# A change to a kernel

A Trainium2 kernel in raw Bass. Each change is traced through the code before it is run; then its result is given, and at the end why.

## The inputs

From the reference program:

~~~python
D_MODEL = 2048
BATCH = 1
SEQ = 512
DEPTH = 1
CHUNK = 64
MIX_WIDTH = D_MODEL
RET_WIDTH = MIX_WIDTH // 2
LRU_WIDTH = MIX_WIDTH - RET_WIDTH
RET_HEADS = 8
RET_HEAD_DIM = RET_WIDTH // RET_HEADS
LRU_BLOCKS = 8
LRU_BLOCK_DIM = LRU_WIDTH // LRU_BLOCKS
CONV_WIDTH = 4
LRU_C = 8.0
ROPE_BASE = 10000.0
PEER_HEADS = 8
PEER_QUERY_DIM = 256
PEER_HALF = PEER_QUERY_DIM // 2
N_KEYS = 128
N_EXPERTS = N_KEYS * N_KEYS
PEER_TOPK = 16
PEER_TOKEN_BLOCK = 128
IN_COLS = 4 * RET_WIDTH + 2 * LRU_WIDTH
DN_ALPHA = (2.0 * DEPTH) ** 0.25
DN_BETA = (8.0 * DEPTH) ** -0.25
LN_EPS = 1e-5
GN_EPS = 1e-6
kernel_name = "hybrid_retention_rglru_peer_deepnorm"
~~~

The reference program's inputs, by name, type and shape:

~~~text
x: float32 [1, 512, 2048]
positions: int32 [1, 512]
w_in: float32 [1, 2048, 6144]
w_out: float32 [1, 2048, 2048]
conv_w: float32 [1, 4, 1024]
conv_b: float32 [1, 1024]
w_ra: float32 [1, 8, 128, 128]
b_ra: float32 [1, 1024]
w_ri: float32 [1, 8, 128, 128]
b_ri: float32 [1, 1024]
lru_lambda: float32 [1, 1024]
ln1_g: float32 [1, 2048]
ln1_b: float32 [1, 2048]
w_pq: float32 [1, 2048, 2048]
sub_keys: float32 [1, 8, 2, 128, 128]
peer_u: float32 [1, 16384, 2048]
peer_v: float32 [1, 16384, 2048]
ln2_g: float32 [1, 2048]
ln2_b: float32 [1, 2048]
~~~

## The kernel

This version passes the check below. Parts that the changes do not touch are left out, as marked.

~~~python
from contextlib import ExitStack
import concourse.bass as bass
from concourse import mybir
F32 = mybir.dt.float32
I32 = mybir.dt.int32
U32 = mybir.dt.uint32
ALU = mybir.AluOpType
ACT = mybir.ActivationFunctionType
AX = mybir.AxisListType
P = 128
SEQ = 512
D = 2048
TT = SEQ // P
KT = D // P
HEADS = 8
CHUNK = 64
K = 16
NKEYS = 128
NW = 4
BANK = 512
COLS = 512
NG = 8
NG1 = 4
EXPERTS = NKEYS * NKEYS
CHUNKS = EXPERTS // COLS
DENSE = TT - 1
ALPHA = 2.0 ** 0.25
LN_EPS = 1e-5
GN_EPS = 1e-6
LRU_C = 8.0
NEG = -3.0e38
ROUND = 1.5 * 2.0 ** 23
U_VG, U_LRU, U_QK, U_OUT, U_PQ, U_PEER = 0, 16, 32, 48, 64, 80
U_END = U_PEER + NW * CHUNKS
def two_pi_parts():
    import math
    parts, rest = [], 2 * math.pi
    for n in range(4):
        step = 2.0 ** (-9 - 12 * n)
        part = float(int(rest / step)) * step if n < 3 else rest
        parts.append(part)
        rest -= part
    return parts
def build(nc, x_tok, x_t, positions, w_units, u_units, gate_w, chan, sub_t, ln1_t, ln_rows, peer_u, peer_v,
          ident_c, decay_c, freq_c, iota_c, base_c, out):
    ctx = ExitStack()
    with ctx:
        def sb(name, shape, dt=F32):
            return ctx.enter_context(nc.sbuf_tensor(name, shape, dt))
        def sem(name):
            return ctx.enter_context(nc.semaphore(name))
        big = sb("big", [P, KT * SEQ + 2 * NKEYS])
        vg = sb("vg", [P, TT, D])
        ring = sb("ring", [P, NG, D])
        h_tok = sb("h_tok", [P, TT, D])
        rows = sb("rows", [P, 2, D])
        work = sb("work", [P, 10 * BANK])
        mid = sb("mid", [P, 4 * BANK])
        ident = sb("ident", [P, P])
        iota = sb("iota", [P, K])
        chan_sb = sb("chan_sb", [P, 8, HEADS])
        c8 = sb("c8", [P, HEADS])
        small = sb("small", [P, 128])
        topk = sb("topk", [P, 200])
        freq = sb("freq", [P, 1])
        base = sb("base", [P, TT * HEADS + 1])
        ln1_col = sb("ln1_col", [P, 2, KT])
        xT = big[:, 0:KT * SEQ].rearrange("p (k t) -> p k t", k=KT)
        keys = big[:, :].rearrange("p (g n) -> p g n", n=2 * NKEYS)
        keys_by_unit = big[:, 0:KT * SEQ].rearrange("p (t m n) -> p t m n", t=TT, n=NKEYS)
        hT = vg[:, :, :].rearrange("p t d -> p (t d)").rearrange("p (k t) -> p k t", k=KT)
        mixT = ring[:, 0:4, :].rearrange("p s d -> p (s d)").rearrange("p (k t) -> p k t", k=KT)
        wslot = [ring[:, NG - NW + s, :] for s in range(NW)]
        decay = rows[:, :, :].rearrange("p a d -> p (a d)").rearrange("p (h t) -> p h t", h=HEADS)
        w = [work[:, n * BANK:(n + 1) * BANK] for n in range(10)]
        cosT, sinT = mid[:, 0:BANK], mid[:, BANK:2 * BANK]
        sub_sb = mid[:, :].rearrange("p (n k) -> p n k", k=NKEYS)
        wgate = mid[:, 2 * BANK:3 * BANK].rearrange("p (b a n) -> p b a n", b=2, a=2)
        xc = [w[0], w[1]]
        rgate, igate, a_t, th, gelu_gr, den, s_in, hscan = w[2], w[3], w[4], w[5], w[6], w[7], w[8], w[9]
        qT, kT, rot = [w[0], w[1]], [w[2], w[3]], [w[4], w[5]]
        probs = work[:, 6 * BANK:10 * BANK].rearrange("p (i t) -> p i t", i=TT)
        normed = mid[:, 2 * BANK:3 * BANK].rearrange("p (c e) -> p c e", c=TT)
        qpT = [w[0], w[1]]
        score_st = work[:, 0:3072].rearrange("p (b t e) -> p b t e", b=2, t=DENSE)
        s_cp, s_low = work[:, 3072:3328], work[:, 3328:3456]
        cand, cand_low = work[:, 3456:3712], work[:, 3712:3968]
        eidx = work[:, 3968:4496].bitcast(U32)
        vidx = work[:, 4496:5024].bitcast(U32)
        gates = mid[:, 768:1296]
        acc0 = rows[:, 0, :]
        rows2 = vg[:, 0:2, :]
        pick = mid[:, 0:256].rearrange("p (k j) -> p k j", j=K)
        pick2 = mid[:, 256:512].rearrange("p (k j) -> p k j", j=K)
        act_u = mid[:, 512:544].rearrange("p (b j) -> p b j", b=2)
        act_g = mid[:, 544:560]
        wgt = mid[:, 560:576]
        eidx_st = mid[:, 576:608].bitcast(U32).rearrange("p (b j) -> p b j", b=2)
        vidx_st = mid[:, 608:640].bitcast(U32).rearrange("p (b j) -> p b j", b=2)
        v1, v2 = topk[:, 0:16], topk[:, 16:32]
        i1, i2, ci = topk[:, 32:48].bitcast(U32), topk[:, 48:64].bitcast(U32), topk[:, 64:80].bitcast(U32)
        i1f, i2f = topk[:, 80:96], topk[:, 96:112]
        vs = topk[:, 112:128]
        c1, c2 = topk[:, 128:144].bitcast(U32), topk[:, 144:160].bitcast(U32)
        cf, e1 = topk[:, 160:176], topk[:, 176:192]
        ssum, rsum = topk[:, 192:193], topk[:, 193:194]
        stats = small[:, 0:96].rearrange("p (t c s) -> p t c s", t=TT, c=4)
        mv = small[:, 96:104].rearrange("p (t s) -> p t s", t=TT)
        sd, rstd = small[:, 104:108], small[:, 108:112]
        lam = [small[:, 8 * n:8 * n + 8] for n in range(8)]
        ang, turns, hi_turns, prod = w[2], w[3], w[4], w[5]
        pos_i = work[:, 3072:3584].bitcast(I32)
        psum = ctx.enter_context(nc.psum_tensor("psum", [P, 8, BANK], F32))
        def bank(n):
            return psum[:, n, :]
        x_landed = [sem(f"x_landed{n}") for n in range(4)]
        w_landed = [sem(f"w_landed{n}") for n in range(NW)]
        consts_landed = sem("consts_landed")
        decay_landed = sem("decay_landed")
        tok_landed = sem("tok_landed")
# ... lines 121 to 125 left out
        vg_bank_done = sem("vg_bank_done")
        vg_bank_free = sem("vg_bank_free")
# ... lines 128 to 154 left out
        keys_copied = sem("keys_copied")
        exp_in = sem("exp_in")
        exp_out = sem("exp_out")
        g_landed = [sem(f"g_landed{n}") for n in range(NG)]
        slot_seen_free = sem("slot_seen_free")
        u_used = sem("u_used")
        v_used = sem("v_used")
        gelu_out = sem("gelu_out")
        score_bank_done = sem("score_bank_done")
        score_copied = sem("score_copied")
        score_stored = [sem("score_stored0"), sem("score_stored1")]
        staged = sem("staged")
        val_landed = [sem("val_landed0"), sem("val_landed1")]
        wgt_ready = sem("wgt_ready")
        y_ready = sem("y_ready")
        y_stored = sem("y_stored")
        products = nc.dram_tensor("products", (DENSE * P * EXPERTS, 1), F32, kind="Internal").ap()
        products_v = products.rearrange("(t p e) a -> p t (e a)", t=DENSE, e=EXPERTS)
        out_v = out.rearrange("b (t p) d -> (b t) p d", p=P)
        block = ctx.enter_context(nc.Block())
        @block.sync
        def _(sp):
            for s in range(NW):
                sp.dma_start(xT[:, 4 * s:4 * s + 4, :], x_t[s]).then_inc(x_landed[s], 16)
                sp.dma_start(wslot[s], w_units[s]).then_inc(w_landed[s], 16)
            with sp.Fori(1, U_PEER // NW) as r:
# ... lines 181 to 187 left out
            sp.wait_ge(y_ready, 1)
            sp.dma_start(out_v[0], acc0).then_inc(y_stored, 16)
            with sp.Fori(1, TT) as t:
                sp.wait_ge(y_ready, t + 1)
                sp.dma_start(out_v[t], h_tok[:, bass.ds(t, 1), :].rearrange("p a d -> p (a d)")
                             ).then_inc(y_stored, 16)
            sp.wait_ge(y_stored, 16 * TT)
        @block.scalar
        def _(act):
            act.dma_start(chan_sb[:, :, :], chan).then_inc(consts_landed, 16)
            act.dma_start(freq[:, :], freq_c).then_inc(consts_landed, 16)
            act.dma_start(pos_i, positions.partition_broadcast(P)).then_inc(consts_landed, 16)
            act.dma_start(ident[:, :], ident_c).then_inc(consts_landed, 16)
            act.dma_start(iota[:, :], iota_c).then_inc(consts_landed, 16)
            act.dma_start(ln1_col[:, :, :], ln1_t).then_inc(consts_landed, 16)
            act.dma_start(base[:, :], base_c).then_inc(consts_landed, 16)
            act.dma_start(decay, decay_c).then_inc(decay_landed, 16)
            act.dma_start(h_tok[:, :, :], x_tok).then_inc(tok_landed, 16)
            act.wait_ge(lam_ready, 1)
            act.activation(lam[2], lam[1], ACT.Exp, scale=-1.0).then_inc(lam_ready, 1)
            act.wait_ge(trig_ready, 1)
            act.activation(sinT, sinT, ACT.Sin).then_inc(sin_done, 1)
            act.activation(cosT, cosT, ACT.Sin).then_inc(sin_done, 1)
            act.sem_inc(vg_bank_free, TT)
            for g in range(4):
                for t in range(TT):
                    act.wait_ge(vg_bank_done, TT * g + t + 1)
                    act.activation(vg[:, t, g * COLS:(g + 1) * COLS], bank(t),
                                   ACT.Copy if g < 2 else ACT.Silu).then_inc(vg_bank_free, 1)
            def lru(g, p):
                act.wait_ge(gates_mm, g + 1)
                if not isinstance(g, int) or g >= 1:
                    act.wait_ge(lru_done, g)
                act.activation(rgate, bank(4 * p + 2), ACT.Sigmoid, bias=chan_sb[:, 5, bass.ds(g, 1)])
                act.activation(igate, bank(4 * p + 3), ACT.Sigmoid, bias=chan_sb[:, 6, bass.ds(g, 1)])
                act.drain()
                act.activation(a_t, rgate, ACT.Exp, scale=c8[:, bass.ds(g, 1)])
                act.activation(th, rgate, ACT.Tanh, scale=c8[:, bass.ds(g, 1)]).then_inc(lru_act, 1)
                act.wait_ge(units_done, U_LRU + 2 * g + 2)
                act.activation(gelu_gr, bank(4 * p + 1), ACT.Gelu_apprx_tanh).then_inc(lru_act, 1)
# ... lines 228 to 248 left out
            def peer_q(n, p):
                act.wait_ge(units_done, U_PQ + n + 1)
                if not isinstance(n, int) or n >= 2:
                    act.wait_ge(key_mm, n - 1)
                act.activation(qpT[p], bank(p), ACT.Copy).then_inc(qp_copied, 1)
            def peer_s(n, p):
                act.wait_ge(key_mm, n + 1)
                act.activation(keys_by_unit[:, :, bass.ds(n, 1), :].rearrange("p t a n -> p t (a n)"),
                               bank(2 + p).rearrange("p (t n) -> p t n", t=TT),
                               ACT.Copy).then_inc(keys_copied, 1)
            for n in range(4):
                peer_q(n, n % 2)
                if n:
                    peer_s(n - 1, (n - 1) % 2)
            with act.Fori(1, 4) as r:
                for m in range(4):
                    peer_q(4 * r + m, m % 2)
                    peer_s(4 * r + m - 1, (m - 1) % 2)
            peer_s(15, 1)
            def softmax(g):
                act.wait_ge(exp_in, g + 1)
                act.activation(e1, cf, ACT.Exp, accum_out=ssum).then_inc(exp_out, 1)
            def chunk(c, b, first):
                if not first:
                    act.wait_ge(score_stored[b], 8 * (c - b))
                for t in range(DENSE):
                    act.wait_ge(score_bank_done, DENSE * c + t + 1)
                    act.activation(score_st[:, b, t, :], bank(DENSE * b + t), ACT.Copy).then_inc(score_copied, 1)
                act.wait_ge(score_copied, DENSE * (c + 1) + 2 * DENSE)
                act.dma_start(products_v[:, :, bass.ds(c * COLS, COLS)], score_st[:, b, :, :]
                              ).then_inc(score_stored[b], 16)
            def sparse_group(h, first):
                act.wait_ge(u_used, h * K + K)
                act.activation(act_g, act_u[:, 0, :], ACT.Gelu_apprx_tanh).then_inc(gelu_out, 1)
                softmax(4 * h + 1)
                chunk(4 * h, 0, first)
                chunk(4 * h + 1, 1, first)
                for n in (2, 3, 4):
                    softmax(4 * h + n)
                chunk(4 * h + 2, 0, False)
                chunk(4 * h + 3, 1, False)
            act.sem_inc(score_copied, 2 * DENSE)
            softmax(0)
            sparse_group(0, True)
            with act.Fori(1, HEADS) as h:
                sparse_group(h, False)
            act.wait_ge(units_done, U_END)
            act.dma_start(rows2, ln_rows[2:4].partition_broadcast(P)).then_inc(rows2_landed, 16)
            def ln2_sd(t):
                act.wait_ge(var_ready, HEADS + 2 + t)
                act.activation(sd[:, 0:1], sd[:, 0:1], ACT.Sqrt).then_inc(sd_ready, 1)
# ... lines 300 to 309 left out
        def _(pool):
            for p in range(2):
                pool.dma_start(wgate[:, p, :, :], gate_w[p]).then_inc(gate_landed[p], 16)
            with pool.Fori(1, HEADS // 2) as r:
                for p in range(2):
                    pool.wait_ge(gates_mm, 2 * r + p - 1)
                    pool.dma_start(wgate[:, p, :, :], gate_w[2 * r + p]).then_inc(gate_landed[p], 16)
            def gather(dst, table, idx, landed):
                pool.sem_inc(slot_seen_free, 1)
                pool.indirect_dma_start(dst, None, table, bass.IndirectOffsetOnAxis(idx, 0)
                                        ).then_inc(landed, 16)
            with pool.Fori(0, HEADS) as g:
                pool.wait_ge(staged, g + 1)
                for j in range(K):
                    s = j % NG1
                    if j >= NG1:
                        pool.wait_ge(u_used, K * g + j - NG1 + 1)
                    gather(ring[:, s, :], peer_u, eidx_st[:, 0, j:j + 1], g_landed[s])
                for j in range(K):
                    s = j % NG1
                    if j < NG1:
                        pool.wait_ge(u_used, K * g + K - NG1 + j + 1)
                    else:
                        pool.wait_ge(v_used, K * g + j - NG1 + 1)
                    gather(ring[:, s, :], peer_v, eidx_st[:, 0, j:j + 1], g_landed[s])
            for b in range(2):
                pool.wait_ge(score_stored[b], 16 * CHUNKS // 2)
            pool.wait_ge(units_done, U_END)
            with pool.Fori(HEADS // 2, TT * HEADS // 2) as r:
                for par in range(2):
                    g = 2 * r + par
                    pool.wait_ge(staged, g + 1)
                    for j in range(K):
                        gather(act_u[:, par, j:j + 1], products, vidx_st[:, par, j:j + 1], val_landed[par])
                    for j in range(K):
                        s = j % NG
                        pool.wait_ge(v_used, K * g + j - NG + 1)
                        gather(ring[:, s, :], peer_v, eidx_st[:, par, j:j + 1], g_landed[s])
        @block.vector
        def _(dve):
            dve.wait_ge(consts_landed, 16 * 7)
            lam_in = chan_sb[:, 7, :]
            dve.scalar_tensor_tensor(out=lam[1], in0=lam_in, scalar=-1.0, in1=lam_in, op0=ALU.mult, op1=ALU.max).then_inc(lam_ready, 1)
            dve.wait_ge(lam_ready, 2)
            dve.tensor_scalar(lam[3], lam[2], 2.0, None, ALU.add)
# ... lines 355 to 400 left out
            dve.drain()
            dve.tensor_scalar(cosT, prod, -1.0, 1.5707963267948966, ALU.mult, ALU.add).then_inc(trig_ready, 1)
            dve.wait_ge(sin_done, 2)
            def conv(g, p):
                dve.wait_ge(units_done, U_LRU + 2 * g + 1)
                src = bank(4 * p)
                def tap(n):
                    return chan_sb[:, n, bass.ds(g, 1)]
                dve.tensor_scalar(xc[p], src, tap(3), tap(4), ALU.mult, ALU.add)
                for back in range(1, 4):
                    dve.drain()
                    last = dve.scalar_tensor_tensor(out=xc[p][:, back:SEQ], in0=src[:, 0:SEQ - back],
                                                    scalar=tap(3 - back), in1=xc[p][:, back:SEQ],
                                                    op0=ALU.mult, op1=ALU.add)
                last.then_inc(conv_done, 1)
# ... lines 416 to 442 left out
            lru(HEADS - 1, 1)
            def rotate(src, dst, done):
                dve.tensor_tensor(rot[0], src, cosT, ALU.mult)
                dve.tensor_tensor(rot[1][0:64], src[64:128], sinT[64:128], ALU.mult)
                dve.tensor_tensor(rot[1][64:128], src[0:64], sinT[0:64], ALU.mult)
                dve.drain()
                dve.tensor_tensor(dst, rot[0], rot[1], ALU.add).then_inc(done, 1)
                dve.drain()
            def rotate_q(h, p):
                dve.wait_ge(units_done, U_QK + 2 * h + 1)
                rotate(bank(p), qT[p], rot_q)
            def rotate_k(h, p):
                dve.wait_ge(units_done, U_QK + 2 * h + 2)
                rotate(bank(2 + p), kT[p], rot_k)
            def mask(h):
                for i in range(TT):
                    n = SEQ - P * i
                    dve.wait_ge(scores_mm, TT * h + i + 1)
                    dve.tensor_tensor(probs[:, i, 0:n], bank(4 + i % 2)[:, 0:n],
                                      decay[:, bass.ds(h, 1), 0:n].rearrange("p a t -> p (a t)"),
                                      ALU.mult).then_inc(masked, 1)
            def group_norm(h, p):
# ... lines 465 to 471 left out
                dve.drain()
                dve.tensor_scalar(sd, mv[:, :, 1], GN_EPS, None, ALU.add).then_inc(var_ready, 1)
                dve.wait_ge(sd_ready, h + 1)
                dve.reciprocal(rstd, sd)
# ... lines 476 to 482 left out
                dve.drain()
            dve.wait_ge(decay_landed, 16)
            rotate_q(0, 0)
            rotate_k(0, 0)
# ... lines 487 to 499 left out
            for h in range(HEADS):
                dve.wait_ge(ret_tr, h + 1)
                dve.tensor_copy(mixT[:, h, :], bank(4 + h % 3)).then_inc(ret_copied, 1)
            dve.wait_ge(tok_landed, 16)
            with dve.Fori(0, 4) as c:
                for t in range(TT):
                    dve.wait_ge(mix_bank_done, TT * c + t + 1)
                    cols = h_tok[:, t, bass.ds(c * COLS, COLS)]
                    dve.scalar_tensor_tensor(out=cols, in0=cols, scalar=ALPHA, in1=bank(t), op0=ALU.mult,
                                             op1=ALU.add).then_inc(mix_added, 1)
                    dve.drain()
                    dve.bn_stats(stats[:, t, bass.ds(c, 1), :].rearrange("p a s -> p (a s)"), cols)
# ... lines 512 to 514 left out
            dve.drain()
            dve.tensor_scalar(sd, mv[:, :, 1], LN_EPS, None, ALU.add).then_inc(var_ready, 1)
            dve.wait_ge(sd_ready, HEADS + 1)
            dve.reciprocal(rstd, sd)
            dve.drain()
            for t in range(TT):
                dve.tensor_scalar(h_tok[:, t, :], h_tok[:, t, :], mv[:, t, 0:1], rstd[:, t:t + 1],
                                  ALU.subtract, ALU.mult).then_inc(ln1_normed, 1)
            dve.wait_ge(rows_landed, 16)
            dve.wait_ge(h_tr, KT)
            for t in range(TT):
                dve.drain()
                dve.tensor_tensor(h_tok[:, t, :], h_tok[:, t, :], rows[:, 0, :], ALU.mult)
                dve.drain()
                dve.tensor_tensor(h_tok[:, t, :], h_tok[:, t, :], rows[:, 1, :], ALU.add)
            dve.drain()
            def top16(vals, idx, src, low):
                dve.max(vals[:, 0:8], src)
                dve.drain()
                dve.max_index(idx[:, 0:8], vals[:, 0:8], src)
                dve.match_replace(low, vals[:, 0:8], src, NEG)
                dve.drain()
                dve.max(vals[:, 8:16], low)
                dve.drain()
                dve.max_index(idx[:, 8:16], vals[:, 8:16], low)
                dve.drain()
            def over_j(ap):
                return ap.rearrange("p (k a) -> p k a", a=1).broadcast_to([P, K, K])
            def over_k(ap):
                return ap.rearrange("p (a j) -> p a j", a=1).broadcast_to([P, K, K])
            def choose(g):
                dve.tensor_copy(s_cp, keys[:, bass.ds(g, 1), :].rearrange("p a n -> p (a n)"))
                dve.drain()
                top16(v1, i1, s_cp[:, 0:NKEYS], s_low)
                top16(v2, i2, s_cp[:, NKEYS:2 * NKEYS], s_low)
                dve.tensor_tensor(cand.rearrange("p (k j) -> p k j", j=K), over_j(v1), over_k(v2), ALU.add)
                dve.tensor_copy(i1f, i1)
                dve.tensor_copy(i2f, i2)
                dve.drain()
                top16(vs, ci, cand, cand_low)
                dve.tensor_scalar(c1, ci, 4, None, ALU.logical_shift_right)
                dve.tensor_scalar(c2, ci, 15, None, ALU.bitwise_and)
                dve.drain()
                dve.tensor_copy(cf, c1)
                dve.drain()
                dve.tensor_tensor(pick, over_j(cf), over_k(iota[:, :]), ALU.is_equal)
                dve.drain()
                dve.tensor_tensor(pick2, pick, over_k(i1f), ALU.mult)
                dve.drain()
                dve.tensor_reduce(e1, pick2, AX.X, ALU.add)
                dve.tensor_copy(cf, c2)
                dve.drain()
                dve.tensor_tensor(pick, over_j(cf), over_k(iota[:, :]), ALU.is_equal)
                dve.drain()
                dve.tensor_tensor(pick2, pick, over_k(i2f), ALU.mult)
                dve.drain()
                dve.tensor_reduce(cf, pick2, AX.X, ALU.add)
                dve.drain()
                span = bass.ds(g * K, K)
                dve.scalar_tensor_tensor(out=e1, in0=e1, scalar=float(NKEYS), in1=cf, op0=ALU.mult,
                                         op1=ALU.add)
                dve.drain()
                dve.tensor_copy(eidx[:, span], e1)
                dve.tensor_scalar(vidx[:, span], e1, base[:, bass.ds(g, 1)], None, ALU.add)
                dve.drain()
                dve.tensor_scalar(cf, vs, vs[:, 0:1], None, ALU.subtract).then_inc(exp_in, 1)
                dve.wait_ge(exp_out, g + 1)
                dve.reciprocal(rsum, ssum)
                dve.drain()
                dve.tensor_scalar(gates[:, span], e1, rsum, None, ALU.mult)
                dve.drain()
            dve.wait_ge(keys_copied, 2 * HEADS)
            dve.memset(keys[:, TT * HEADS, :], 0.0)
            dve.drain()
            choose(0)
            dve.tensor_scalar(acc0, h_tok[:, 0, :], ALPHA, None, ALU.mult)
            dve.drain()
            def stage(g, par):
                dve.tensor_copy(vidx_st[:, par, :], vidx[:, bass.ds(g * K, K)])
                dve.tensor_copy(eidx_st[:, par, :], eidx[:, bass.ds(g * K, K)])
                dve.drain().then_inc(staged, 1)
            def weigh(g):
                dve.wait_ge(gelu_out, g + 1)
                dve.tensor_tensor(wgt, act_g, gates[:, bass.ds(g * K, K)], ALU.mult).then_inc(wgt_ready, 1)
                dve.wait_ge(wgt_ready, g + 1)
            def add_rows(g, acc, slots, landed):
                for j in range(K):
                    s = j % slots
                    dve.wait_ge(g_landed[s], landed(s, j // slots))
                    if j:
                        dve.wait_ge(v_used, K * g + j)
                    dve.scalar_tensor_tensor(out=acc, in0=ring[:, s, :], scalar=wgt[:, j:j + 1], in1=acc,
                                             op0=ALU.mult, op1=ALU.add).then_inc(v_used, 1)
                dve.wait_ge(v_used, K * g + K)
            def second_ln(t, acc):
                for c in range(4):
                    dve.bn_stats(stats[:, 0, c, :], acc[:, c * BANK:(c + 1) * BANK])
                dve.drain()
                dve.bn_aggr(mv[:, 0, :], stats[:, 0, :, :])
                dve.drain()
                dve.tensor_scalar(sd[:, 0:1], mv[:, 0, 1:2], LN_EPS, None, ALU.add).then_inc(var_ready, 1)
                dve.wait_ge(sd_ready, HEADS + 2 + t)
                dve.reciprocal(rstd[:, 0:1], sd[:, 0:1])
                dve.drain()
                dve.tensor_scalar(acc, acc, mv[:, 0, 0:1], rstd[:, 0:1], ALU.subtract, ALU.mult)
                dve.drain()
                dve.tensor_tensor(acc, acc, rows2[:, 0, :], ALU.mult)
                dve.drain()
                dve.tensor_tensor(acc, acc, rows2[:, 1, :], ALU.add).then_inc(y_ready, 1)
            with dve.Fori(0, HEADS) as g:
                stage(g, 0)
                for j in range(K):
                    s = j % NG1
                    dve.wait_ge(g_landed[s], 16 * (8 * g + j // NG1 + 1))
                    dve.scalar_tensor_tensor(out=ring[:, s, :], in0=ring[:, s, :], scalar=1.0,
                                             in1=h_tok[:, 0, :], op0=ALU.mult, op1=ALU.mult,
                                             accum_out=act_u[:, 0, j:j + 1]).then_inc(u_used, 1)
                choose(4 * g + 1)
                weigh(g)
                add_rows(g, acc0, NG1, lambda s, n: 16 * (8 * g + 4 + n + 1))
                for n in (2, 3, 4):
                    choose(4 * g + n)
            stage(HEADS, 0)
            dve.wait_ge(rows2_landed, 16)
            second_ln(0, acc0)
            with dve.Fori(1, TT) as t:
                acc = h_tok[:, bass.ds(t, 1), :].rearrange("p a d -> p (a d)")
                dve.tensor_scalar(acc, acc, ALPHA, None, ALU.mult)
                dve.drain()
                with dve.Fori(0, HEADS // 2) as hp:
                    for par in range(2):
                        g = t * HEADS + 2 * hp + par
                        stage(g + 1, 1 - par)
                        weigh(g)
                        add_rows(g, acc, NG, lambda s, n: (16 * 8 * HEADS if s < NG1 else 0)
# ... lines 650 to 652 left out
        def _(pe):
            def stationary_unit(dst, slot, source, wait=None):
                wt = wslot[slot].rearrange("p (k n) -> p k n", n=P)
                for k in range(KT):
                    if wait is not None:
                        pe.wait_ge(wait, k + 1)
                    mm = pe.matmul(dst, wt[:, k, :], source[:, k, :], start=(k == 0), stop=(k == KT - 1))
                mm.then_inc(units_done, 1)
            def moving_group(c, source, order, first_unit, done, freed, extra=None):
                for q in range(4):
                    pe.wait_ge(w_landed[q], 16 * (first_unit // NW + c + 1))
                    wt = wslot[q].rearrange("p (k n) -> p k n", n=COLS)
                    if extra is not None:
                        extra(q)
                    for t in range(TT):
                        if q == 0 and freed is not None:
                            pe.wait_ge(*freed(t))
                        for k in range(4):
                            mm = pe.matmul(bank(t), source[:, order[4 * q + k], P * t:P * t + P], wt[:, k, :],
                                           start=(q == 0 and k == 0), stop=(q == 3 and k == 3))
                        if q == 3:
                            mm.then_inc(done, 1)
                    if q < 3:
                        mm.then_inc(units_done, 1)
                    else:
                        pe.drain().then_inc(units_done, 1)
            for n in range(4):
                pe.wait_ge(x_landed[n], 16)
            with pe.Fori(0, 4) as c:
                moving_group(c, xT, list(range(KT)), U_VG, vg_bank_done,
                             lambda t: (vg_bank_free, TT * c + t + 1))
            def lru_gates(g, p):
                pe.wait_ge(gate_landed[p], 8 * (g - p) + 16)
                pe.wait_ge(conv_done, g + 1)
                pe.matmul(bank(4 * p + 2), wgate[:, p, 0, :], xc[p], start=True, stop=True)
                pe.matmul(bank(4 * p + 3), wgate[:, p, 1, :], xc[p], start=True, stop=True).then_inc(gates_mm, 1)
            def lru_block(g, p, first):
                pe.wait_ge(w_landed[2 * p], 16 * (U_LRU // 4) + 8 * (g - p) + 16)
                if not first:
                    pe.wait_ge(lru_done, g - 1)
                stationary_unit(bank(4 * p), 2 * p, xT)
            def lru_block_gr(g, p):
                pe.wait_ge(w_landed[2 * p + 1], 16 * (U_LRU // 4) + 8 * (g - p) + 16)
                stationary_unit(bank(4 * p + 1), 2 * p + 1, xT)
            pe.wait_ge(vg_bank_free, 5 * TT)
            lru_block(0, 0, True)
            lru_block_gr(0, 0)
            lru_block(1, 1, True)
            lru_gates(0, 0)
            lru_block_gr(1, 1)
            with pe.Fori(1, HEADS // 2) as r:
                for p in range(2):
                    g = 2 * r + p
                    lru_block(g, p, False)
                    lru_gates(g - 1, 1 - p)
                    lru_block_gr(g, p)
            lru_gates(HEADS - 1, 1)
            def head_q(h, p, first):
                pe.wait_ge(w_landed[2 * p], 16 * (U_QK // 4) + 8 * (h - p) + 16)
                if not first:
                    pe.wait_ge(rot_q, h - 1)
                stationary_unit(bank(p), 2 * p, xT)
            def head_k(h, p, first):
                pe.wait_ge(w_landed[2 * p + 1], 16 * (U_QK // 4) + 8 * (h - p) + 16)
                if not first:
                    pe.wait_ge(rot_k, h - 1)
                stationary_unit(bank(2 + p), 2 * p + 1, xT)
            def scores(h, p, first=False):
                pe.wait_ge(rot_q, h + 1)
                pe.wait_ge(rot_k, h + 1)
                for i in range(TT):
                    if not (first and i < 2):
                        pe.wait_ge(masked, TT * h + i - 1)
                    pe.matmul(bank(4 + i % 2)[:, 0:SEQ - P * i], kT[p][:, P * i:P * i + P],
                              qT[p][:, P * i:SEQ], start=True, stop=True).then_inc(scores_mm, 1)
            def outputs(h, p):
                pe.wait_ge(masked, TT * (h + 1))
                for c in range(TT):
                    for i in range(c + 1):
                        mm = pe.matmul(bank(6 + p)[:, P * c:P * c + P], probs[:, i, P * (c - i):P * (c - i + 1)],
                                       vg[:, i, bass.ds(P * h, P)], start=(i == 0), stop=(i == c))
                mm.then_inc(o_mm, 1)
# ... lines 735 to 750 left out
            def turn_retention(q):
                if q != 2:
                    return
                for h in range(HEADS):
                    pe.wait_ge(ret_done, h + 1)
                    if h >= 3:
                        pe.wait_ge(ret_copied, h - 2)
                    for t in range(TT):
                        mm = pe.transpose(bank(4 + h % 3)[:, P * t:P * t + P],
                                          vg[:, t, 1024 + P * h:1024 + P * h + P], ident[:, :])
                    mm.then_inc(ret_tr, 1)
                pe.wait_ge(ret_copied, HEADS)
# ... lines 763 to 768 left out
            for k in range(KT):
# ... lines 770 to 774 left out
                mm.then_inc(h_tr, 1)
            pe.wait_ge(h_copied, KT)
            def queries(n, p, slot, r, first):
                pe.wait_ge(w_landed[slot], 16 * (U_PQ // 4 + r + 1))
                if not first:
                    pe.wait_ge(qp_copied, n - 1)
                stationary_unit(bank(p), slot, hT)
            def key_scores(n, p, first):
                pe.wait_ge(qp_copied, n + 1)
                if not first:
                    pe.wait_ge(keys_copied, n - 1)
                for t in range(TT):
                    mm = pe.matmul(bank(2 + p)[:, P * t:P * t + P], qpT[p][:, P * t:P * t + P],
                                   sub_sb[:, bass.ds(n, 1), :].rearrange("p a k -> p (a k)"),
                                   start=True, stop=True)
                mm.then_inc(key_mm, 1)
# ... lines 791 to 820 left out
_OUT_SHAPE = (1, SEQ, D)
def _constants():
# ... lines 823 to 829 left out
    decay = np.zeros((P, HEADS, SEQ), np.float32)
# ... lines 831 to 833 left out
    return {
# ... lines 835 to 839 left out
        "iota_c": np.tile(np.arange(K, dtype=np.float32), (P, 1)),
    }
def _stationary(wt, columns):
    return wt[:, columns].reshape(KT, P, -1, P).transpose(2, 1, 0, 3).reshape(-1, P, KT * P)
def _moving(wt, order):
    t = wt.reshape(KT, P, -1, COLS)[order]
    return t.reshape(4, 4, P, -1, COLS).transpose(3, 0, 2, 1, 4).reshape(-1, P, 4 * COLS)
def kernel(x, positions, w_in, w_out, conv_w, conv_b, w_ra, b_ra, w_ri, b_ri, lru_lambda,
# ... lines 848 to 852 left out
    def turns(a, b):
        return np.concatenate([np.r_[s + P * n:s + P * n + P] for n in range(HEADS) for s in (a, b)])
    natural = list(range(KT))
# ... lines 856 to 882 left out
    aps = {n: nc.dram_tensor(n, a.shape, mybir.dt.from_np(a.dtype), kind="ExternalInput").ap()
           for n, a in arrays.items()}
    out = nc.dram_tensor("out", _OUT_SHAPE, F32, kind="ExternalOutput").ap()
# ... lines 886 to 889 left out
~~~

## The check

Each version is built for the chip and then run in the instruction-level simulator with its race detector on. The run must end, and the outputs must be finite and agree with the reference within bounds. A version can fail by a data race, a semaphore race, a deadlock, NaN or inf, wrong values, a read of memory that it has not written, or a refusal by the build. The simulator fills memory that was never written with NaN and refuses most reads of bytes that still belong to an earlier tile.

## Change 1, to the kernel above

~~~diff
--- before.py
+++ after.py
@@ -61,7 +61,7 @@
         chan_sb = sb("chan_sb", [P, 8, HEADS])
         c8 = sb("c8", [P, HEADS])
         small = sb("small", [P, 128])
-        topk = sb("topk", [P, 200])
+        topk = sb("topk", [P, 260])
         freq = sb("freq", [P, 1])
         base = sb("base", [P, TT * HEADS + 1])
         ln1_col = sb("ln1_col", [P, 2, KT])
@@ -83,14 +83,14 @@
         normed = mid[:, 2 * BANK:3 * BANK].rearrange("p (c e) -> p c e", c=TT)
         qpT = [w[0], w[1]]
         score_st = work[:, 0:3072].rearrange("p (b t e) -> p b t e", b=2, t=DENSE)
-        s_cp, s_low = work[:, 3072:3328], work[:, 3328:3456]
+        s_cp, s_low = work[:, 3072:3328], mid[:, 1296:1552]
         cand, cand_low = work[:, 3456:3712], work[:, 3712:3968]
         eidx = work[:, 3968:4496].bitcast(U32)
         vidx = work[:, 4496:5024].bitcast(U32)
         gates = mid[:, 768:1296]
         acc0 = rows[:, 0, :]
         rows2 = vg[:, 0:2, :]
-        pick = mid[:, 0:256].rearrange("p (k j) -> p k j", j=K)
+        pick1 = mid[:, 0:256].rearrange("p (k j) -> p k j", j=K)
         pick2 = mid[:, 256:512].rearrange("p (k j) -> p k j", j=K)
         act_u = mid[:, 512:544].rearrange("p (b j) -> p b j", b=2)
         act_g = mid[:, 544:560]
@@ -102,8 +102,9 @@
         i1f, i2f = topk[:, 80:96], topk[:, 96:112]
         vs = topk[:, 112:128]
         c1, c2 = topk[:, 128:144].bitcast(U32), topk[:, 144:160].bitcast(U32)
-        cf, e1 = topk[:, 160:176], topk[:, 176:192]
-        ssum, rsum = topk[:, 192:193], topk[:, 193:194]
+        c1f, c2f, e1, e2 = (topk[:, 160 + 16 * n:176 + 16 * n] for n in range(4))
+        less, expo = topk[:, 224:240], topk[:, 240:256]
+        ssum, rsum = topk[:, 256:257], topk[:, 257:258]
         stats = small[:, 0:96].rearrange("p (t c s) -> p t c s", t=TT, c=4)
         mv = small[:, 96:104].rearrange("p (t s) -> p t s", t=TT)
         sd, rstd = small[:, 104:108], small[:, 108:112]
@@ -164,6 +165,7 @@
         score_copied = sem("score_copied")
         score_stored = [sem("score_stored0"), sem("score_stored1")]
         staged = sem("staged")
+        staged_v = sem("staged_v")
         val_landed = [sem("val_landed0"), sem("val_landed1")]
         wgt_ready = sem("wgt_ready")
         y_ready = sem("y_ready")
@@ -201,15 +203,15 @@
             act.dma_start(iota[:, :], iota_c).then_inc(consts_landed, 16)
             act.dma_start(ln1_col[:, :, :], ln1_t).then_inc(consts_landed, 16)
             act.dma_start(base[:, :], base_c).then_inc(consts_landed, 16)
-            act.dma_start(decay, decay_c).then_inc(decay_landed, 16)
-            act.dma_start(h_tok[:, :, :], x_tok).then_inc(tok_landed, 16)
             act.wait_ge(lam_ready, 1)
             act.activation(lam[2], lam[1], ACT.Exp, scale=-1.0).then_inc(lam_ready, 1)
             act.wait_ge(trig_ready, 1)
             act.activation(sinT, sinT, ACT.Sin).then_inc(sin_done, 1)
             act.activation(cosT, cosT, ACT.Sin).then_inc(sin_done, 1)
-            act.sem_inc(vg_bank_free, TT)
             for g in range(4):
+                if g == 1:
+                    act.dma_start(decay, decay_c).then_inc(decay_landed, 16)
+                    act.dma_start(h_tok[:, :, :], x_tok).then_inc(tok_landed, 16)
                 for t in range(TT):
                     act.wait_ge(vg_bank_done, TT * g + t + 1)
                     act.activation(vg[:, t, g * COLS:(g + 1) * COLS], bank(t),
@@ -267,7 +269,7 @@
             peer_s(15, 1)
             def softmax(g):
                 act.wait_ge(exp_in, g + 1)
-                act.activation(e1, cf, ACT.Exp, accum_out=ssum).then_inc(exp_out, 1)
+                act.activation(expo, less, ACT.Exp, accum_out=ssum).then_inc(exp_out, 1)
             def chunk(c, b, first):
                 if not first:
                     act.wait_ge(score_stored[b], 8 * (c - b))
@@ -278,14 +280,15 @@
                 act.dma_start(products_v[:, :, bass.ds(c * COLS, COLS)], score_st[:, b, :, :]
                               ).then_inc(score_stored[b], 16)
             def sparse_group(h, first):
+                softmax(4 * h + 1)
+                chunk(4 * h, 0, first)
                 act.wait_ge(u_used, h * K + K)
                 act.activation(act_g, act_u[:, 0, :], ACT.Gelu_apprx_tanh).then_inc(gelu_out, 1)
-                softmax(4 * h + 1)
-                chunk(4 * h, 0, first)
+                softmax(4 * h + 2)
                 chunk(4 * h + 1, 1, first)
-                for n in (2, 3, 4):
-                    softmax(4 * h + n)
+                softmax(4 * h + 3)
                 chunk(4 * h + 2, 0, False)
+                softmax(4 * h + 4)
                 chunk(4 * h + 3, 1, False)
             act.sem_inc(score_copied, 2 * DENSE)
             softmax(0)
@@ -318,20 +321,31 @@
                 pool.sem_inc(slot_seen_free, 1)
                 pool.indirect_dma_start(dst, None, table, bass.IndirectOffsetOnAxis(idx, 0)
                                         ).then_inc(landed, 16)
-            with pool.Fori(0, HEADS) as g:
-                pool.wait_ge(staged, g + 1)
-                for j in range(K):
-                    s = j % NG1
-                    if j >= NG1:
-                        pool.wait_ge(u_used, K * g + j - NG1 + 1)
-                    gather(ring[:, s, :], peer_u, eidx_st[:, 0, j:j + 1], g_landed[s])
+            def first_tile_v(g):
                 for j in range(K):
                     s = j % NG1
                     if j < NG1:
                         pool.wait_ge(u_used, K * g + K - NG1 + j + 1)
                     else:
                         pool.wait_ge(v_used, K * g + j - NG1 + 1)
-                    gather(ring[:, s, :], peer_v, eidx_st[:, 0, j:j + 1], g_landed[s])
+                    gather(ring[:, s, :], peer_v, eidx_st[:, 1, j:j + 1], g_landed[s])
+            def first_tile_u(g, first):
+                for j in range(K):
+                    s = j % NG1
+                    if j >= NG1:
+                        pool.wait_ge(u_used, K * g + j - NG1 + 1)
+                    elif not first:
+                        pool.wait_ge(v_used, K * g - NG1 + j + 1)
+                    gather(ring[:, s, :], peer_u, eidx_st[:, 0, j:j + 1], g_landed[s])
+            pool.wait_ge(staged, 1)
+            first_tile_u(0, True)
+            with pool.Fori(1, HEADS) as g:
+                pool.wait_ge(staged_v, g)
+                first_tile_v(g - 1)
+                pool.wait_ge(staged, g + 1)
+                first_tile_u(g, False)
+            pool.wait_ge(staged_v, HEADS)
+            first_tile_v(HEADS - 1)
             for b in range(2):
                 pool.wait_ge(score_stored[b], 16 * CHUNKS // 2)
             pool.wait_ge(units_done, U_END)
@@ -528,15 +542,19 @@
                 dve.drain()
                 dve.tensor_tensor(h_tok[:, t, :], h_tok[:, t, :], rows[:, 1, :], ALU.add)
             dve.drain()
-            def top16(vals, idx, src, low):
-                dve.max(vals[:, 0:8], src)
-                dve.drain()
-                dve.max_index(idx[:, 0:8], vals[:, 0:8], src)
-                dve.match_replace(low, vals[:, 0:8], src, NEG)
-                dve.drain()
-                dve.max(vals[:, 8:16], low)
-                dve.drain()
-                dve.max_index(idx[:, 8:16], vals[:, 8:16], low)
+            def top16(*jobs):
+                for vals, idx, src, low in jobs:
+                    dve.max(vals[:, 0:8], src)
+                dve.drain()
+                for vals, idx, src, low in jobs:
+                    dve.max_index(idx[:, 0:8], vals[:, 0:8], src)
+                    dve.match_replace(low, vals[:, 0:8], src, NEG)
+                dve.drain()
+                for vals, idx, src, low in jobs:
+                    dve.max(vals[:, 8:16], low)
+                dve.drain()
+                for vals, idx, src, low in jobs:
+                    dve.max_index(idx[:, 8:16], vals[:, 8:16], low)
                 dve.drain()
             def over_j(ap):
                 return ap.rearrange("p (k a) -> p k a", a=1).broadcast_to([P, K, K])
@@ -545,43 +563,40 @@
             def choose(g):
                 dve.tensor_copy(s_cp, keys[:, bass.ds(g, 1), :].rearrange("p a n -> p (a n)"))
                 dve.drain()
-                top16(v1, i1, s_cp[:, 0:NKEYS], s_low)
-                top16(v2, i2, s_cp[:, NKEYS:2 * NKEYS], s_low)
+                top16((v1, i1, s_cp[:, 0:NKEYS], s_low[:, 0:NKEYS]),
+                      (v2, i2, s_cp[:, NKEYS:2 * NKEYS], s_low[:, NKEYS:2 * NKEYS]))
                 dve.tensor_tensor(cand.rearrange("p (k j) -> p k j", j=K), over_j(v1), over_k(v2), ALU.add)
                 dve.tensor_copy(i1f, i1)
                 dve.tensor_copy(i2f, i2)
                 dve.drain()
-                top16(vs, ci, cand, cand_low)
+                top16((vs, ci, cand, cand_low))
                 dve.tensor_scalar(c1, ci, 4, None, ALU.logical_shift_right)
                 dve.tensor_scalar(c2, ci, 15, None, ALU.bitwise_and)
                 dve.drain()
-                dve.tensor_copy(cf, c1)
-                dve.drain()
-                dve.tensor_tensor(pick, over_j(cf), over_k(iota[:, :]), ALU.is_equal)
-                dve.drain()
-                dve.tensor_tensor(pick2, pick, over_k(i1f), ALU.mult)
-                dve.drain()
-                dve.tensor_reduce(e1, pick2, AX.X, ALU.add)
-                dve.tensor_copy(cf, c2)
-                dve.drain()
-                dve.tensor_tensor(pick, over_j(cf), over_k(iota[:, :]), ALU.is_equal)
-                dve.drain()
-                dve.tensor_tensor(pick2, pick, over_k(i2f), ALU.mult)
-                dve.drain()
-                dve.tensor_reduce(cf, pick2, AX.X, ALU.add)
+                dve.tensor_copy(c1f, c1)
+                dve.tensor_copy(c2f, c2)
+                dve.drain()
+                dve.tensor_tensor(pick1, over_j(c1f), over_k(iota[:, :]), ALU.is_equal)
+                dve.tensor_tensor(pick2, over_j(c2f), over_k(iota[:, :]), ALU.is_equal)
+                dve.drain()
+                dve.tensor_tensor(pick1, pick1, over_k(i1f), ALU.mult)
+                dve.tensor_tensor(pick2, pick2, over_k(i2f), ALU.mult)
+                dve.drain()
+                dve.tensor_reduce(e1, pick1, AX.X, ALU.add)
+                dve.tensor_reduce(e2, pick2, AX.X, ALU.add)
+                dve.tensor_scalar(less, vs, vs[:, 0:1], None, ALU.subtract).then_inc(exp_in, 1)
                 dve.drain()
                 span = bass.ds(g * K, K)
-                dve.scalar_tensor_tensor(out=e1, in0=e1, scalar=float(NKEYS), in1=cf, op0=ALU.mult,
+                dve.scalar_tensor_tensor(out=e1, in0=e1, scalar=float(NKEYS), in1=e2, op0=ALU.mult,
                                          op1=ALU.add)
                 dve.drain()
                 dve.tensor_copy(eidx[:, span], e1)
                 dve.tensor_scalar(vidx[:, span], e1, base[:, bass.ds(g, 1)], None, ALU.add)
                 dve.drain()
-                dve.tensor_scalar(cf, vs, vs[:, 0:1], None, ALU.subtract).then_inc(exp_in, 1)
                 dve.wait_ge(exp_out, g + 1)
                 dve.reciprocal(rsum, ssum)
                 dve.drain()
-                dve.tensor_scalar(gates[:, span], e1, rsum, None, ALU.mult)
+                dve.tensor_scalar(gates[:, span], expo, rsum, None, ALU.mult)
                 dve.drain()
             dve.wait_ge(keys_copied, 2 * HEADS)
             dve.memset(keys[:, TT * HEADS, :], 0.0)
@@ -597,15 +612,15 @@
                 dve.wait_ge(gelu_out, g + 1)
                 dve.tensor_tensor(wgt, act_g, gates[:, bass.ds(g * K, K)], ALU.mult).then_inc(wgt_ready, 1)
                 dve.wait_ge(wgt_ready, g + 1)
-            def add_rows(g, acc, slots, landed):
-                for j in range(K):
+            def add_rows(g, acc, slots, landed, js=range(K)):
+                for j in js:
                     s = j % slots
                     dve.wait_ge(g_landed[s], landed(s, j // slots))
                     if j:
                         dve.wait_ge(v_used, K * g + j)
                     dve.scalar_tensor_tensor(out=acc, in0=ring[:, s, :], scalar=wgt[:, j:j + 1], in1=acc,
                                              op0=ALU.mult, op1=ALU.add).then_inc(v_used, 1)
-                dve.wait_ge(v_used, K * g + K)
+                dve.wait_ge(v_used, K * g + js[-1] + 1)
             def second_ln(t, acc):
                 for c in range(4):
                     dve.bn_stats(stats[:, 0, c, :], acc[:, c * BANK:(c + 1) * BANK])
@@ -621,19 +636,30 @@
                 dve.tensor_tensor(acc, acc, rows2[:, 0, :], ALU.mult)
                 dve.drain()
                 dve.tensor_tensor(acc, acc, rows2[:, 1, :], ALU.add).then_inc(y_ready, 1)
-            with dve.Fori(0, HEADS) as g:
-                stage(g, 0)
-                for j in range(K):
+            def stage_first(g, side, signal):
+                dve.tensor_copy(eidx_st[:, side, :], eidx[:, bass.ds(g * K, K)]).then_inc(signal, 1)
+            def products_u(g, js):
+                for j in js:
                     s = j % NG1
                     dve.wait_ge(g_landed[s], 16 * (8 * g + j // NG1 + 1))
                     dve.scalar_tensor_tensor(out=ring[:, s, :], in0=ring[:, s, :], scalar=1.0,
                                              in1=h_tok[:, 0, :], op0=ALU.mult, op1=ALU.mult,
                                              accum_out=act_u[:, 0, j:j + 1]).then_inc(u_used, 1)
+            def landed_first(g):
+                return lambda s, n: 16 * (8 * g + 4 + n + 1)
+            stage_first(0, 0, staged)
+            with dve.Fori(0, HEADS) as g:
+                stage_first(g, 1, staged_v)
+                products_u(g, range(K // 2))
                 choose(4 * g + 1)
+                products_u(g, range(K // 2, K))
+                stage_first(g + 1, 0, staged)
+                choose(4 * g + 2)
                 weigh(g)
-                add_rows(g, acc0, NG1, lambda s, n: 16 * (8 * g + 4 + n + 1))
-                for n in (2, 3, 4):
-                    choose(4 * g + n)
+                add_rows(g, acc0, NG1, landed_first(g), range(K // 2))
+                choose(4 * g + 3)
+                add_rows(g, acc0, NG1, landed_first(g), range(K // 2, K))
+                choose(4 * g + 4)
             stage(HEADS, 0)
             dve.wait_ge(rows2_landed, 16)
             second_ln(0, acc0)
@@ -676,11 +702,12 @@
                         mm.then_inc(units_done, 1)
                     else:
                         pe.drain().then_inc(units_done, 1)
-            for n in range(4):
-                pe.wait_ge(x_landed[n], 16)
-            with pe.Fori(0, 4) as c:
-                moving_group(c, xT, list(range(KT)), U_VG, vg_bank_done,
-                             lambda t: (vg_bank_free, TT * c + t + 1))
+            natural = list(range(KT))
+            moving_group(0, xT, natural, U_VG, vg_bank_done, None,
+                         lambda q: pe.wait_ge(x_landed[q], 16))
+            with pe.Fori(1, 4) as c:
+                moving_group(c, xT, natural, U_VG, vg_bank_done,
+                             lambda t: (vg_bank_free, TT * (c - 1) + t + 1))
             def lru_gates(g, p):
                 pe.wait_ge(gate_landed[p], 8 * (g - p) + 16)
                 pe.wait_ge(conv_done, g + 1)
@@ -694,7 +721,7 @@
             def lru_block_gr(g, p):
                 pe.wait_ge(w_landed[2 * p + 1], 16 * (U_LRU // 4) + 8 * (g - p) + 16)
                 stationary_unit(bank(4 * p + 1), 2 * p + 1, xT)
-            pe.wait_ge(vg_bank_free, 5 * TT)
+            pe.wait_ge(vg_bank_free, 4 * TT)
             lru_block(0, 0, True)
             lru_block_gr(0, 0)
             lru_block(1, 1, True)
~~~

### Trace

1. Hunks in order.
   - `topk` grows from 200 to 260 columns; `s_low` moves to `mid[:, 1296:1552]`; `pick` becomes `pick1`; `cf` and `e1` split into `c1f, c2f, e1, e2, less, expo`, and `ssum`/`rsum` move.
   - New semaphore `staged_v`.
   - ACT issues the `decay` and `h_tok` loads at `g == 1`; `act.sem_inc(vg_bank_free, TT)` goes.
   - `softmax` uses `less` and `expo`; `sparse_group` is reordered.
   - Pool splits into `first_tile_v` (index side 1) and `first_tile_u` (side 0).
   - `top16` takes several jobs; `choose` is regrouped.
   - `add_rows` takes `js`; `stage_first` and `products_u` are new; the first-tile loop is rewritten.
   - PE peels group 0 and waits `x_landed[q]` per quarter; `vg_bank_free` thresholds fall by TT.

2. Does SBUF still fit? Bytes per partition: big 33792, vg 32768, ring 65536, h_tok 32768, rows 16384, work 20480, mid 8192, ident 512, iota 64, chan_sb 256, c8 32, small 512, topk 1040, freq 4, base 132, ln1_col 128. The sum is 212600. The Trainium skill's SBUF page gives about 208 KiB usable. That leaves about 200 bytes, and rounding each tensor to 32 bytes costs 72. It fits.

3. Do the new views overlap? `c1f` 160:176, `c2f` 176:192, `e1` 192:208, `e2` 208:224, `less` 224:240, `expo` 240:256, `ssum` 256, `rsum` 257 are disjoint. `s_low` begins where `gates` (768:1296) ends. Its alias `sub_sb` was last read by `key_scores`, and `dve.wait_ge(keys_copied, 2 * HEADS)` comes before `choose(0)`. Disjoint in space or ordered in time.

4. PE start. Group 0 passes `freed=None`, and the code tests `freed is not None`. The wait on `x_landed[q]` covers k-tiles 4q..4q+3, exactly `xT[:, 4 * s:4 * s + 4, :]`. Group 1, bank 0 waits `vg_bank_free` 1, and group 3, bank 3 waits 12; each is ACT's copy of that bank in the preceding group. The final wait 16 equals 4 groups × 4 copies. The removed increment and the lowered thresholds agree.

5. Moved loads. `consts_landed` still gets seven loads, 112. `decay` and `h_tok` keep their own semaphores, and DVE waits `decay_landed` and `tok_landed` before using them. ACT reaches `g == 1` after four group-0 copies, which need neither. No cycle.

6. `top16` and `choose`. `top16((vs, ci, cand, cand_low))` passes one tuple, so one job. The two-job call uses separate halves of `s_low`, with a drain between each dependent stage. `c1f`, `c2f`, `pick1`, `pick2`, `e1` and `e2` each have a drain before their readers. The in-place multiply reads and writes identical elements, and all operands start at partition 0. `less` raises `exp_in` itself. DVE reads `ssum` and `expo` after `exp_out` g+1, and ACT's next write needs the next `exp_in`, issued after the drain following `gates`. These dependencies hold.

7. First-tile rings. At g=0 Pool gathers U rows, with j=4 waiting `u_used` 1 and j=15 waiting 12. V(0) waits `u_used` 13..16 for j=0..3, then `v_used` 1..12. U(1), j=0..3, waits `v_used` 13..16. DVE expects `g_landed` 16·(8g+1..4) for U and 16·(8g+5..8) for V, matching Pool's order. U(7) and V(7) follow the same formula, ending at 1024 per slot.

8. First-tile index buffers. `stage_first(g, 1, staged_v)` overwrites side 1 after `add_rows(g-1)` waited for all V landings. `stage_first(g + 1, 0, staged)` overwrites side 0 after `products_u` waited for all U landings. `eidx` span g+1 was made by `choose(4g+1)` or earlier. These are ordered.

9. Can the new ACT order hang? For h=0 ACT does `softmax(1)`, chunk 0, waits `u_used` 16, then `softmax(2)`. DVE does eight products, `choose(1)`, eight products, `choose(2)`, then `weigh`. Pool needs only those counts. The tail of each group interleaves `softmax(4h+3)` and `softmax(4h+4)` with DVE's `choose` calls in the same order. The PE score loop is left out, but the printed waits show no cycle.

10. Count `staged` across the phase change. `stage_first(0, 0, staged)` gives 1. The loop's `stage_first(g + 1, 0, staged)` at g=0 gives 2, at g=3 gives 5, at g=7 gives 9. Then `stage(HEADS, 0)` gives 10. Pool's second loop is unchanged: its first trip is r=4, par=0, g=8, waiting `staged` 9. Formerly eight loop stages plus `stage(8, 0)` made that 9; now 9 arrives inside DVE trip 7, before `stage(8, 0)`.

11. Does that early 9 matter? `stage_first` copies only `eidx_st`; it never writes `vidx_st`. Pool at g=8 gathers with `vidx_st[:, 0, j:j + 1]`, whose only writer for this group is `stage(HEADS, 0)`, after the loop. So is there another edge between them?
   - `v_used` from `first_tile_v(7)` reaches only 7·16+12 = 124, inside `add_rows(7)`, before `choose(32)`.
   - `score_stored` needs chunk 31, which ACT issues after `softmax(32)`. That needs `exp_in` 33, raised in the middle of `choose(32)`. DVE afterwards computes indices, waits `exp_out`, writes `gates`, and only then runs `stage(8, 0)`.
   - `units_done` is raised by PE, and no printed PE wait depends on that stage.

   None follows the write. Pool's index read in `mid[:, 608:624]` and DVE's write there are unordered, as are DVE's rewrite of `eidx_st[:, 0, :]` and the V gathers for g=8 that read it.

12. Do later groups race as well? For g=9, Pool waits `staged` 10, again one short. However, the last V gather of g=8 waits `v_used` 128+8 = 136, and DVE raises that in `add_rows(8)`, after `stage(9, 1)` and its drain. Those are ordered indirectly, so the fault lies at g=8. Every `staged` increment comes from DVE in order, so this is an early threshold, not competing increments.

13. Weighing. Space, the ring handshakes and the ACT order hold. The unordered pair at g=8 exists on every schedule, since no semaphore connects it. In time, DVE likely finishes its short tail before the store of chunk 31 lands, so values may even come out right; the race detector should still report `vidx_st`. Stale indices would be a later symptom. The forecast is a data race between DVE's `stage(HEADS, 0)` and Pool's first `products` gather.

Verdict before the run: it fails with a data race (chance of passing: 7 in 100).

### Result

The version failed with a data race.

~~~text
RaceCondition: Single-core race (core 0)
READ(mid) without proper synchronization with prior op WRITE(mid) which is DVE instruction #1840, but this READ is only synchronized with DVE instructions through #1834.
Prior Instruction I-2724 : DVE TensorCopy out=[dt.uint32@mid_set+608:[[2048, 128], [1, 16]]] in=[dt.uint32@work_set+4624:[[5120, 128], [1, 16]]] 
Current Instruction I-1123 :  PL DMACopy out=[dt.float32@mid_set+512:[[2048, 128], [1, 1]]] in=[dt.float32@products_set:[[1, 6291456], [1, 1]], dt.uint32@mid_set+608:[[2048, 128], [1, 1]], R[Pool_last_index_1121]] queue=qPoolDynamic mode=Copy oob_is_err=True cce_op=AluOpType.bypass single_packet=False ant_dge_precooked=False  update:S[val_landed0]+=16
~~~

## Trying a fix

Step 11 found it, on step 10's count. Pool's read #1123 at `mid_set+608` is synchronized only through DVE #1834, while `stage(HEADS, 0)` writes there in #1840. The second Pool loop must count the extra `stage_first` increment, so each group waits for its own `stage`: g + 2.

~~~diff
--- before.py
+++ after.py
@@ -353,5 +353,5 @@
                 for par in range(2):
                     g = 2 * r + par
-                    pool.wait_ge(staged, g + 1)
+                    pool.wait_ge(staged, g + 2)
                     for j in range(K):
                         gather(act_u[:, par, j:j + 1], products, vidx_st[:, par, j:j + 1], val_landed[par])
~~~

`stage(8, 0)` raises `staged` to 10, exactly what g=8 now awaits, and its drain covers both index copies. It also follows `add_rows(7)`, protecting ring slots 0 to 3. For g=31, `stage(31, 1)` supplies 33, so no deadlock follows from the count. The first loop keeps its correct threshold. Memory is unchanged. The remaining risk is a fault in the second phase that the early stop hid, or in left-out lines. Chance of passing: 90 in 100.

The patched version passed the check.

The run confirms the count: with `g + 2` the check passes, in the simulator only, as the patched version was not run on a chip. The patch cures the fault and adds no more order than needed: each second-phase group again waits for its own `stage`, as before the change. No part of the change is given up. The early index copies and the split first-tile gather loops passed together, and neither was tested alone.

## Why change 1 failed

A count orders a read only if it cannot be reached before the write that the read needs. Before the change every `staged` increment came from `stage`, which copies both index buffers and drains, so Pool's `g + 1` could not pass before its own group was staged. The Trainium skill's overview calls unsynchronised access by independent engines a hazard; a chip could use never-staged offsets if Pool gets there first (not run).

The trace in hindsight. The cause was right: steps 10 and 11 found the count and the pair reported. One step says too much: step 11 calls the V gathers for g=8 unordered without exception, but those with j from 8 on wait `v_used` 129 to 136, which DVE raises only after `stage(HEADS, 0)`. The recount gives 212600 bytes with about 200 left, 1024 per ring slot and 136 for the last V wait of g=8, all as written. Step 11's second race, on `eidx_st[:, 0, :]`, is not in the message; only the g=8 gathers that wait 121 to 128 were exposed, and the patched version orders them by the same wait of 10. Step 9 rested on PE score code left out; the patched version's run supports it in the simulator. Step 13's guess about timing remains not run.

To carry over. When a change adds an early increment to a semaphore that a later phase also counts, recount that phase's thresholds and check that each read still follows the write of its buffer, by that count or by another wait, here for `vidx_st` as well as `eidx_st`.
